# A change to a kernel

A Trainium2 kernel in raw Bass. Each change is traced through the code before it is run; then its result is given, and at the end why.

## The inputs

From the reference program:

~~~python
D_MODEL = 1024
BATCH = 1
SEQ = 512
DEPTH = 1
HEAD_DIM = 64
N_HEADS_A = 8
N_KV_A = 2
GROUP_A = N_HEADS_A // N_KV_A
N_HEADS_B = 8
WINDOW = 128
WIN_BLOCK = 128
T5_BUCKETS = 32
T5_MAX_DIST = 128
GRID_W = 64
NA_ROWS = 8
NA_COLS = 16
PEER_HEADS = 8
PEER_KEYS = 128
N_EXPERTS = PEER_KEYS * PEER_KEYS
PEER_QDIM = 256
PEER_HALF = PEER_QDIM // 2
PEER_TOPK = 16
PEER_CHUNK = 128
EPS = 1e-6
NEG = -1e30
W_QA = N_HEADS_A * HEAD_DIM
W_KVA = N_KV_A * HEAD_DIM
W_B = N_HEADS_B * HEAD_DIM
D_MIX = W_QA + W_B
D_IN = W_QA + 2 * W_KVA + 3 * W_B
IN_SPLITS = [W_QA, W_QA + W_KVA, W_QA + 2 * W_KVA, W_QA + 2 * W_KVA + W_B, W_QA + 2 * W_KVA + 2 * W_B]
A_Q_HEADS = 8
A_KV_HEADS = 2
A_GROUP = A_Q_HEADS // A_KV_HEADS
B_HEADS = 4
B_V_DIM = 2 * HEAD_DIM
A_Q = A_Q_HEADS * HEAD_DIM
A_KV = A_KV_HEADS * HEAD_DIM
B_QK = B_HEADS * 2 * HEAD_DIM
B_V = B_HEADS * B_V_DIM
MIX_WIDTH = A_Q + B_V
IN_WIDTH = A_Q + 2 * A_KV + 2 * B_QK + B_V
D_FF = 4 * D_MODEL
ROPE_THETA = 10000.0
def setup_inputs(seed=0):
    out = dict(first_inputs(seed))
    for name, value in second_inputs(seed + 1).items():
        if name != "x":
            out[name + "_2"] = value
    return out
def setup_inputs(seed=0):
    import zlib
    import numpy as np
    out = dict(_drawn_inputs(seed))
    spreads = {}
    factors = {'norm1_g': 4.501,
     'sink_a': 8.0,
     'out_norm_a': 4.168,
     'out_norm_b': 4.125,
     'a_q_norm_g_2': 8.0,
     'a_k_norm_g_2': 8.0,
     'b_q_norm_g_2': 5.29,
     'b_k_norm_g_2': 7.051,
     'lambda_q1_2': 5.926,
     'lambda_k1_2': 4.593,
     'lambda_q2_2': 4.564,
     'lambda_k2_2': 8.0}
    for name, (base, spread) in spreads.items():
        noise = np.random.default_rng([zlib.crc32(name.encode()), seed]).standard_normal(out[name].shape)
        drawn = base * np.exp(spread * noise) if base else spread * noise
        out[name] = __import__('jax').numpy.asarray(drawn.astype(out[name].dtype))
    for name, factor in factors.items():
        out[name] = (out[name] * factor).astype(out[name].dtype)
    return out
~~~

## The kernel

This version passes the check below. Parts that the changes do not touch are left out, as marked.

~~~python
from contextlib import ExitStack
import numpy as np
import concourse.bass as bass
from concourse import mybir
F32 = mybir.dt.float32
U32 = mybir.dt.uint32
BF16 = mybir.dt.bfloat16
F32R = mybir.dt.float32r
ALU = mybir.AluOpType
ACT = mybir.ActivationFunctionType
AX = mybir.AxisListType
D = 1024
S = 512
NT = 4
KB = 256
EPS = 1e-6
NEG = -1e30
LOW = -3.0e38
RING = 6
D_FF = 4096
LAMBDA_INIT = 0.8 - 0.6 * 1.0
class Lane:
    def __init__(self, sem, eng, serial=False):
        self.sem = sem
        self.eng = eng
        self.serial = serial
        self.count = 0
        self.waited = {}
    def wait(self, *tokens):
        for token in tokens:
            if token is None:
                continue
            if isinstance(token, list):
                self.wait(*token)
                continue
            sem, value = token
            if self.waited.get(sem.name, 0) < value:
                self.waited[sem.name] = value
                if self.eng is not None:
                    self.eng.wait_ge(sem, value)
    def do(self, fn, *waits, apart=False):
        self.wait(*waits)
        if self.serial and self.count and not apart:
            self.wait((self.sem, self.count))
        self.count += 1
        if self.eng is not None:
            fn(self.eng).then_inc(self.sem, 1)
        return (self.sem, self.count)
    def quiet(self, fn, *waits):
        self.wait(*waits)
        if self.eng is not None:
            fn(self.eng)
class Landing:
    def __init__(self, sem):
        self.sem = sem
        self.count = 0
    def load(self, lane, out, in_, *waits):
        lane.wait(*waits)
        self.count += 16
        if lane.eng is not None:
            lane.eng.dma_start(out, in_).then_inc(self.sem, 16)
        return (self.sem, self.count)
    def gather(self, lane, out, table, idx, *waits):
        lane.wait(*waits)
        self.count += 16
        if lane.eng is not None:
            lane.eng.indirect_dma_start(out, None, table, bass.IndirectOffsetOnAxis(ap=idx, axis=0)).then_inc(self.sem, 16)
        return (self.sem, self.count)
class Bank:
    def __init__(self, t):
        self.t = t
        self.drained = []
        self.held = False
N_DMA_SEMS = 64
PARTS = [(kb, 16) for kb in (36, 52, 92, 180)] + [(kb, 8) for kb in (60, 68, 76, 84, 92, 100, 108, 116, 124, 164, 172, 180, 188)]
def block_program(nc, a, out):
    with ExitStack() as ctx:
        sems = {n: ctx.enter_context(nc.semaphore(n)) for n in ("pe", "act", "dve", "pool")}
        dma_sems = [ctx.enter_context(nc.semaphore(f"dma{n}")) for n in range(N_DMA_SEMS)]
        parts = {}
        for kb, size in PARTS:
            with nc.sbuf_tensor(f"before{kb}_{size}", [128, kb * KB], F32):
                with nc.sbuf_tensor(f"part{kb}_{size}", [128, size * KB], F32R) as t:
                    parts[kb, size] = t[:, :]
        arena_t = ctx.enter_context(nc.sbuf_tensor("arena", [128, 196 * KB], F32))
        smalls_t = ctx.enter_context(nc.sbuf_tensor("smalls", [128, 8 * KB + 128], F32))
        uint_t = ctx.enter_context(nc.sbuf_tensor("uint", [128, 768], U32))
        psum = [ctx.enter_context(nc.psum_tensor(f"bank{n}", [128, 512], F32)) for n in range(8)]
        mem = (sems, dma_sems, arena_t[:, :], parts, smalls_t[:, :], uint_t[:, :], psum)
        block = ctx.enter_context(nc.Block())
        @block.sync
        def _(e):
            plan(a, out, mem, "sp", e)
        @block.scalar
        def _(e):
            plan(a, out, mem, "act", e)
        @block.vector
        def _(e):
            plan(a, out, mem, "dve", e)
        @block.gpsimd
        def _(e):
            plan(a, out, mem, "pool", e)
        @block.tensor
        def _(e):
            plan(a, out, mem, "pe", e)
def plan(a, out, mem, live, eng):
# ... lines 107 to 111 left out
    sp = Lane(None, eng if live == "sp" else None)
    names = [0]
    def landing():
        names[0] += 1
        return Landing(dma_sems[names[0] - 1])
    def at(kb, words):
        lo = int(kb * KB)
        return arena[:, lo:lo + words]
    banks = [Bank(t) for t in psum]
    turn = [0]
    def bank(among=(2, 3, 4, 5, 6, 7)):
        while True:
            turn[0] += 1
            b = banks[among[turn[0] % len(among)]]
            if not b.held:
                return b
    def hold():
        b = bank()
        b.held = True
        return b
    def release(b, t):
        b.held = False
        b.drained = [t]
    x = at(0, 4096).rearrange("p (i d) -> p i d", i=NT)
    slot = [at(16 + 4 * n, 1024) for n in range(5)]
    w_raw = [at(36 + 8 * n, 2048) for n in range(3)]
    ada_w = [at(108 + 8 * n, 2048).rearrange("p (k n) -> p k n", k=8) for n in range(8)]
    qz = at(124, 16 * 512).rearrange("p (m z t) -> p m z t", m=8, z=2)
    kT = at(156, 5 * 512).rearrange("p (m t) -> p m t", m=5)
    v1 = at(166, 4 * 640).rearrange("p (i n) -> p i n", i=NT)
    hT = [parts[kb, 16].rearrange("p (k t) -> p k t", k=8) for kb in (92, 180)]
# ... lines 143 to 145 left out
    keysT = [at(84, 1024), at(104, 1024)]
    o = at(180, 4096).rearrange("p (i d) -> p i d", i=NT)
    prob = [at(108 + 2 * n, 512) for n in range(4)]
    probT = [at(116 + 2 * n, 512).rearrange("p (k q) -> p k q", k=4) for n in range(3)]
# ... lines 150 to 159 left out
    used = [0]
    def small(words):
        lo = used[0]
        used[0] += words
        assert used[0] <= 8 * KB + 128
        return smalls[:, lo:lo + words]
    ident = small(128)
    eps = small(1)
    one = small(128)
    brow = [at(176 + n, 256) if n < 4 else at(24 + n, 256) for n in range(8)]
    c_col = small(8)
    c_tmp = small(8)
    sink = small(8)
    gain_o = small(8)
    stats = small(64)
    mx = small(64).rearrange("p (i h) -> p i h", i=NT)
    nm = small(64).rearrange("p (i h) -> p i h", i=NT)
    rs = small(64).rearrange("p (i h) -> p i h", i=NT)
    iota = small(16)
    gate_w = [small(128) for _ in range(2)]
    z = small(128)
    zg = small(128)
    diag = [at(16 + 0.5 * n, 128) for n in range(3)]
    top_i = uint[:, 0:256]
    top_c = uint[:, 256:384]
    tmp_u = uint[:, 384:512]
    idx = [uint[:, 512:640], uint[:, 640:768]]
    l_const = landing()
    l_x = [landing() for _ in range(NT)]
    l_c = landing()
    t_c = l_c.load(sp, c_col, a["c"])
    t_x = [l_x[i].load(sp, x[:, i, :], a["x"][128 * i:128 * i + 128, :]) for i in range(NT)]
    l_g1 = landing()
    t_g1 = l_g1.load(sp, slot[0], a["norm1_g"].partition_broadcast(128))
    l_const.load(act, ident, a["ident"])
    l_const.load(act, iota, a["iota"].partition_broadcast(128))
    l_const.load(act, sink, a["sink"].partition_broadcast(128))
    t_const = l_const.load(act, gain_o, a["gain_o"])
    t_ones = [dve.do(lambda e: e.memset(one, 1.0)), dve.do(lambda e: e.memset(eps, EPS))]
    t = act.do(lambda e: e.activation(c_tmp, c_col, ACT.Exp, scale=-1.0), t_c)
    t = dve.do(lambda e: e.tensor_scalar(c_tmp, c_tmp, 1.0, None, ALU.add), t, t_c)
    t = dve.do(lambda e: e.reciprocal(c_tmp, c_tmp), t)
    t_cs = dve.do(lambda e: e.tensor_tensor(c_tmp, c_tmp, c_col, ALU.mult), t)
    l_ada = [landing() for _ in range(8)]
    l_brow = [landing() for _ in range(8)]
    l_win = [landing() for _ in range(3)]
    ada_read = [None] * 8
    landed = {}
    def ada_place(n):
        return n if n < 8 else n % 2
    def load_ada(n):
        s = ada_place(n)
        cols = slice(256 * n, 256 * n + 256)
        tw = l_ada[s].load(sp, ada_w[s], a["w_ada"][:, cols].rearrange("(k p) n -> p k n", p=128), ada_read[s])
        tb = l_brow[s].load(sp, brow[s][0:1, :], a["b_ada"][:, cols], ada_read[s])
        landed[n] = [tw, tb]
    ada_sum = [at(32 + n, 256) for n in range(2)]
    sum_read = [None, None]
    summed = {}
    def ada_columns(n):
        s, v = ada_place(n), ada_sum[n % 2]
        t = dve.do(lambda e: e.tensor_scalar(v, ada_w[s][:, 0, :], c_tmp[:, 0:1], None, ALU.mult), landed[n], t_cs, sum_read[n % 2])
        for k in range(1, 8):
            t = dve.do(lambda e: e.scalar_tensor_tensor(v, ada_w[s][:, k, :], c_tmp[:, k:k + 1], v, ALU.mult, ALU.add), t)
        ada_read[s] = summed[n] = dve.do(lambda e: e.tensor_tensor(v[0:1, :], v[0:1, :], brow[s][0:1, :], ALU.add), t)
    def ada_total(n):
        b = bank()
        sum_read[n % 2] = pe.do(lambda e: e.matmul(b.t[:, 0:256], one, ada_sum[n % 2], start=True, stop=True),
                                summed[n], t_ones, b.drained)
        return b, sum_read[n % 2]
    def shift_chunk(n, dst, free):
        b, t = ada_total(n)
        b.drained = [act.do(lambda e: e.activation(dst, b.t[:, 0:256], ACT.Copy), t, free)]
        return b.drained[0]
    def scale_chunk(n, gain, free):
        b, t = ada_total(n)
        b.drained = [dve.do(lambda e: e.scalar_tensor_tensor(gain, b.t[:, 0:256], 1.0, gain, ALU.add, ALU.mult), t, free)]
        return b.drained[0]
    H = [slice(0, 512), slice(512, 1024)]
    Q = [slice(256 * n, 256 * n + 256) for n in range(4)]
    for n in range(8):
        load_ada(n)
    win_v = a["w_in"].rearrange("(k p) n -> p k n", p=128)
    raw_read = [None] * 3
    win_land = {}
    def load_win(c):
        if c < 9:
            win_land[c] = l_win[c % 3].load(sp, w_raw[c % 3].rearrange("p (k n) -> p k n", k=8),
                                            win_v[:, :, 256 * c:256 * c + 256], raw_read[c % 3])
    for c in range(3):
        load_win(c)
    t_ada = []
    for n in range(9):
        if n < 8:
            ada_columns(n)
        if n > 0:
            t_ada.append(shift_chunk(n - 1, slot[1][:, Q[n - 1]], None) if n < 5 else scale_chunk(n - 1, slot[0][:, Q[n - 5]], t_g1))
    ada_first = list(ada_read)
    load_ada(8)
    load_ada(9)
    def inverse_rms(ss, width, *waits):
        t = act.do(lambda e: e.activation(ss, ss, ACT.Sqrt, bias=eps, scale=1.0 / width), t_ones, *waits)
        return dve.do(lambda e: e.reciprocal(ss, ss), t)
    def inverse_rms_steps(ss, width, *waits):
        t = act.do(lambda e: e.activation(ss, ss, ACT.Sqrt, bias=eps, scale=1.0 / width), t_ones, *waits)
        yield
        return dve.do(lambda e: e.reciprocal(ss, ss), t)
    def sum_squares(src, scratch, dst, *waits):
        return act.do(lambda e: e.activation(scratch, src, ACT.Square, accum_out=dst), *waits)
    ss1 = stats[:, 0:4]
    for i in range(NT):
        t = sum_squares(x[:, i, :], slot[2], ss1[:, i:i + 1], t_x[i])
    t_r1 = inverse_rms(ss1, D, t)
    def transpose_blocks(src, n, copy_to, waits, lanes):
        done = []
        for f in range(0, n, 4):
            b = bank()
            m = min(4, n - f)
            for q in range(m):
                fn = lambda e, q=q: e.transpose(b.t[:, 128 * q:128 * q + 128], src[:, 128 * (f + q):128 * (f + q) + 128], ident)
                if q < m - 1:
                    pe.quiet(fn, waits, t_const, b.drained)
                else:
                    t = pe.do(fn, waits, t_const, b.drained)
            view = b.t[:, 0:128 * m].rearrange("p (k q) -> p k q", k=m)
            b.drained = [copy_to(f, m, view, t, lanes[(f // 4) % len(lanes)])]
            done += b.drained
        return done
    def copy(lane, dst, src, *waits):
        if lane is act:
            return act.do(lambda e: e.activation(dst, src, ACT.Copy), *waits)
        return dve.do(lambda e: e.tensor_copy(dst, src), *waits)
    def split(hi, lo, src, *waits, lane=dve):
        t = act.do(lambda e: e.activation(hi, src, ACT.Copy), *waits)
        return lane.do(lambda e: e.tensor_tensor(lo, src, hi.bitcast(F32), ALU.subtract), t, *waits)
    def product(out_ap, lhs, rhs, first, last_, waits, tell=False):
        pe.quiet(lambda e: e.matmul(out_ap, lhs[0], rhs[0], start=first, stop=False), waits)
        pe.quiet(lambda e: e.matmul(out_ap, lhs[0], rhs[1], start=False, stop=False))
        fn = lambda e: e.matmul(out_ap, lhs[1], rhs[0], start=False, stop=last_)
        if last_ or tell:
            return pe.do(fn)
        pe.quiet(fn)
    hn = [slot[2], at(172, 1024)]
    t_hn_read = [None, None]
    t_hT = []
    for i in range(NT):
        dst = hn[i % 2]
        t = dve.do(lambda e, i=i, dst=dst: e.scalar_tensor_tensor(dst, x[:, i, :], ss1[:, i:i + 1], slot[0], ALU.mult, ALU.mult),
                   t_r1, t_ada, t_x[i], t_hn_read[i % 2])
        t = dve.do(lambda e, dst=dst: e.tensor_tensor(dst, dst, slot[1], ALU.add), t)
        t_norm1 = t
        cols = slice(128 * i, 128 * i + 128)
        tt = transpose_blocks(dst, 8, lambda f, m, view, t, lane: split(
            hT[0][:, f:f + m, cols], hT[1][:, f:f + m, cols], view, t), [t], [act])
        t_hn_read[i % 2] = (pe.sem, pe.count)
        t_hT += tt
    t_zero = [pool.do(lambda e: e.memset(qz[64:128, :, 0, :], 0.0), ada_first), pool.do(lambda e: e.memset(qz[0:64, :, 1, :], 0.0))]
    l_g2 = landing()
    t_g2 = l_g2.load(sp, slot[0], a["norm2_g"].partition_broadcast(128), t_norm1)
    targets = [(slot[2], t_hn_read), (slot[1], t_norm1), (slot[0], t_g2), (slot[3], ada_first)]
    t_mod = [[], [], [], []]
    rest = list(range(8, 24))
    def begin_ada():
        if rest:
            n = rest[0]
            ada_columns(n)
            if n + 2 < 24:
                load_ada(n + 2)
    def end_ada():
        if rest:
            n = rest.pop(0)
            which = (n - 8) // 4
            dst, free = targets[which]
            fn = scale_chunk if which == 2 else shift_chunk
            t_mod[which].append(fn(n, dst[:, Q[n % 4]], free))
    t_q, t_k = [None] * 8, [None] * 5
    w_hi = [parts[60 + 8 * n, 8] for n in range(2)]
    w_lo = [parts[76 + 8 * n, 8] for n in range(2)]
    t_win, win_read = {}, [None] * 2
    def split_win(c):
        if c < 9:
            t_win[c] = raw_read[c % 3] = split(w_hi[c % 2], w_lo[c % 2], w_raw[c % 3], win_land[c], win_read[c % 2], lane=pool)
            load_win(c + 3)
    split_win(0)
    for c in range(9):
        split_win(c + 1)
        wv = [w[c % 2].rearrange("p (k n) -> p k n", k=8) for w in (w_hi, w_lo)]
        for m in (2 * c, 2 * c + 1):
            begin_ada()
            if m < 13:
                b = bank()
                for k in range(8):
                    t = product(b.t[:, :], [w[:, k, 128 * (m % 2):128 * (m % 2) + 128] for w in wv], [h[:, k, :] for h in hT],
                                k == 0, k == 7, [t_win[c], t_hT, b.drained])
                if m < 4 or 5 <= m < 9:
                    n = m if m < 4 else m - 1
                    act.do(lambda e: e.activation(qz[0:64, n, 0, :], b.t[0:64, :], ACT.Copy, scale=0.125), t, t_zero, ada_first)
                    t_q[n] = act.do(lambda e: e.activation(qz[64:128, n, 1, :], b.t[64:128, :], ACT.Copy, scale=0.125))
                    b.drained = [t_q[n]]
                else:
                    n = 0 if m == 4 else m - 8
                    t_k[n] = copy(dve, kT[:, n, :], b.t[:, :], t, t_hn_read, ada_first)
                    b.drained = [t_k[n]]
            else:
                lo, wd, tiles = (128, 128, range(NT)) if m == 13 else (0, 256, (0, 1) if m % 2 == 0 else (2, 3))
                dst = 0 if m == 13 else 128 + 256 * (c - 7)
                for i in tiles:
                    b = bank()
                    for k in range(8):
                        t = product(b.t[:, 0:wd], [h[:, k, 128 * i:128 * i + 128] for h in hT], [w[:, k, lo:lo + wd] for w in wv],
                                    k == 0, k == 7, [t_win[c], t_hT, b.drained])
                    t_v = copy(act, v1[:, i, dst:dst + wd], b.t[:, 0:wd], t, t_hn_read, ada_first)
                    b.drained = [t_v]
            end_ada()
        win_read[c % 2] = (pe.sem, pe.count)
    t_proj = (pe.sem, pe.count)
    assert not rest
    t_ada_read = ada_read + sum_read
    t_gate1, t_shift2, t_scale2, t_gate2 = t_mod
    l_wout, l_ba, l_keys = landing(), landing(), landing()
    t_ba = l_ba.load(sp, bias_a, a["bias_a"].rearrange("h p j -> p h j"), t_proj)
    t_wout = l_wout.load(act, w_out, a["w_out"].rearrange("(k p) n -> p k n", p=128), t_proj)
    l_bb = [landing() for _ in range(4)]
    bb_read = [None] * 4
    n_prob, n_probT = 4, 3
# ... lines 385 to 387 left out
    t_o = {}
    units = [(i, g, h) for i in range(NT) for g in (0, 1) for h in range(8)]
    def att_scores(u):
        i, g, h = units[u]
        lo, hi = (max(0, i - 1), min(NT - 1, i + 1)) if g == 0 else (0, NT - 1)
        nk = hi - lo + 1
        if g == 0:
            m, km, par = h % 4, 0, h // 4
            j0 = 128 * (lo - i + 1)
            bias, landed_b = bias_a[:, h, j0:j0 + 128 * nk], t_ba
        else:
            m, km, par = 4 + h // 2, 1 + h // 2, h % 2
            s = h % 4
            landed_b = l_bb[s].load(sp, bias_b[s], a["bias_b"][h, 128 * i:128 * i + 128, :], bb_read[s], t_proj)
            bias = bias_b[s]
        b = bank()
        t = pe.do(lambda e: e.matmul(b.t[:, 0:128 * nk], qz[:, m, par, 128 * i:128 * i + 128],
                                     kT[:, km, 128 * lo:128 * hi + 128], start=True, stop=True),
                  t_q[m], t_k[km], t_zero, b.drained)
        P = prob[u % n_prob][:, 0:128 * nk]
        c = 8 * g + h
        first = sink[:, h:h + 1] if g == 0 else LOW
        t = dve.do(lambda e: e.tensor_tensor_reduce(out=P, in0=b.t[:, 0:128 * nk], in1=bias, scale=1.0, scalar=first,
                                                    op0=ALU.add, op1=ALU.max, accum_out=mx[:, i, c:c + 1]),
                   t, landed_b, t_const, prob_read[u % n_prob])
        b.drained = [t]
        if g == 1:
            bb_read[s] = t
        t = dve.do(lambda e: e.tensor_scalar(nm[:, i, c:c + 1], mx[:, i, c:c + 1], -1.0, None, ALU.mult), t)
        return act.do(lambda e: e.activation(P, P, ACT.Exp, bias=nm[:, i, c:c + 1], accum_out=rs[:, i, c:c + 1]), t)
    def att_transpose(u, t):
        i, g, h = units[u]
        nk = (min(NT - 1, i + 1) - max(0, i - 1) + 1) if g == 0 else NT
        PT = probT[u % n_probT]
        tt = transpose_blocks(prob[u % n_prob], nk, lambda f, m, view, t, lane: copy(
            lane, PT[:, 0:m, :], view, t, probT_read[u % n_probT]), [t], [act if u % 2 else dve])
        prob_read[u % n_prob] = (pe.sem, pe.count)
        return tt
    def att_values(u, t):
        i, g, h = units[u]
        lo, hi = (max(0, i - 1), min(NT - 1, i + 1)) if g == 0 else (0, NT - 1)
        nk = hi - lo + 1
        if h == 0:
# ... lines 431 to 433 left out
        PT = probT[u % n_probT]
# ... lines 435 to 460 left out
    def sums(i):
        for g in (0, 1):
            t = sum_squares(o[:, i, 512 * g:512 * g + 512], junk[:, 0:512], ss_o[:, i, g:g + 1], t_o[i, g], t_proj)
        return t
    def mix(i, t_ro):
        for g in (0, 1):
            part = o[:, i, 512 * g:512 * g + 512]
            t = act.do(lambda e: e.activation(part, part, ACT.Copy, scale=ss_o[:, i, g:g + 1]), t_ro)
        mT = mixT[i % 2]
        def scaled(f, m, view, t, lane):
            gain = gain_o[:, f:f + m].unsqueeze(2).to_broadcast([128, m, 128])
            return dve.do(lambda e: e.tensor_tensor(mT[:, f:f + m, :], view, gain, ALU.mult), t, mixT_read[i % 2], t_const)
        mixed[i] = transpose_blocks(o[:, i, :], 8, scaled, [t], [dve]), (pe.sem, pe.count)
# ... lines 474 to 497 left out
    def outputs(tiles, t_ro):
        for i in tiles:
            if i not in mixed:
                mix(i, t_ro)
                yield
            if i + 1 in tiles:
                mix(i + 1, t_ro)
                yield
            yield from project_out(i)
    def inverse_rms_end(steps):
        try:
            next(steps)
        except StopIteration as end:
            return end.value
    prob_done, trans_done = {}, {}
    n_u = len(units)
# ... lines 514 to 529 left out
    t_att = (pe.sem, pe.count)
    l_wq = [landing() for _ in range(4)]
    wq_v = a["w_query"].rearrange("(k p) n -> p k n", p=128)
    t_wq = [l_wq[n].load(sp, w_q[:, :, 512 * n:512 * n + 512], wq_v[:, :, 512 * n:512 * n + 512], t_att) for n in range(4)]
    t_keys = [l_keys.load(sp, keysT[n], a["keysT"][:, 1024 * n:1024 * n + 1024], t_att, bb_read) for n in (0, 1)][-1]
    for _ in first_out:
        pass
    t_ro = inverse_rms_end(t_ro)
    other_out = outputs([2, 3], t_ro)
    h2T = at(172, 1024).rearrange("p (k q) -> p k q", k=8)
    top_v = small(256).rearrange("p (h b k) -> p h b k", h=8, b=2)
    top_f = small(256).rearrange("p (h b k) -> p h b k", h=8, b=2)
    top_s = small(128).rearrange("p (h k) -> p h k", h=8)
    ci_f = small(128)
    e_f = [small(128), small(128)]
    red = small(8)
    ti_v = top_i.rearrange("p (h b k) -> p h b k", h=8, b=2)
    tc_v = top_c.rearrange("p (h k) -> p h k", h=8)
    last = {"h2T": None, "score": None, "gate": [None, None]}
    ready = {}
    def top16(heads, t):
        t = [t] * len(heads)
        def each(fn):
            for n, head in enumerate(heads):
                t[n] = dve.do(lambda e: fn(e, *head), t[n], apart=n > 0)
        each(lambda e, src, v, ix: e.max(v[:, 0:8], src))
        yield
# ... lines 557 to 564 left out
    def choose(i, gathered):
        tt = transpose_blocks(h2[:, i, :], 8, lambda f, m, view, t, lane: copy(
            lane, h2T[:, f:f + m, :], view, t, last["h2T"], t_att), [t_h2[i]], [act])
        yield
        qT_read = [last["score"], last["score"]]
        t_best = []
        def best(n, t):
            for h in (2 * n, 2 * n + 1):
                for t_b in top16([(score[:, 256 * h + 128 * half:256 * h + 128 * half + 128], top_v[:, h, half, :],
                                   ti_v[:, h, half, :]) for half in (0, 1)], t):
                    yield
                t = t_b
            t_best.append(t)
# ... lines 578 to 701 left out
    def after_gather(i, t_acc, z_last):
        t2 = slot[1]
        for half in (0, 1):
            t = dve.do(lambda e, half=half: e.tensor_tensor(t2[:, H[half]], acc[half].t[:, :], slot[3][:, H[half]], ALU.mult), t_acc, t_gate2, last.get("t2"))
            acc[half].drained = [t]
        t = dve.do(lambda e: e.tensor_tensor(x[:, i, :], x[:, i, :], t2, ALU.add), t)
        yield
        ssf = stats[:, 16 + i:17 + i]
        ssa = stats[:, 20 + i:21 + i]
        t = sum_squares(x[:, i, :], t2, ssf, t)
        t = inverse_rms(ssf, D, t)
        t = dve.do(lambda e: e.scalar_tensor_tensor(x[:, i, :], x[:, i, :], ssf, slot[2], ALU.mult, ALU.mult), t, t_fg)
        yield
        t = sum_squares(x[:, i, :], t2, ssa, t)
        t = inverse_rms(ssa, D, t)
        t = last["gains"] = dve.do(lambda e: e.scalar_tensor_tensor(t2, x[:, i, :], ssa, slot[4], ALU.mult, ALU.mult), t, t_ag)
        yield
        t_hT2[i] = transpose_blocks(t2, 8, lambda f, m, view, t, lane: copy(
            lane, hT2[i][:, f:f + m, :], view, t, z_last), [t], [act])
        last["t2"] = (pe.sem, pe.count)
        yield
    def chain(*gens):
        for g in gens:
            yield from g
# ... lines 726 to 760 left out
    for i in range(NT):
        work = []
        if i > 0:
            work.append(after_gather(i - 1, t_acc, last["z"]))
        if i == 0:
            work += [rest_of_0, choose(1, None)]
        elif i < 3:
            work.append(choose(i + 1, last["idx_read"]))
        else:
            work += [project2(0), project2(1), project2(2)]
        t_acc = gather_tile(i, chain(*work))
        if i == 2:
            t_chosen = [t for pair in ready[3] for t in pair] + [last["h2T"]]
            w2_v = a["w_in_2"].rearrange("(k p) n -> p k n", p=128)
            t_win2 = [l_win2.load(sp, w_in2[k], w2_v[:, k, :], t_chosen) for k in range(8)][-1]
    qz2 = at(36, 16 * 512).rearrange("p (m z t) -> p m z t", m=8, z=2)
    kT2 = at(88, 5 * 512).rearrange("p (m t) -> p m t", m=5)
    sq = slot[4]
    gain = at(24, 1664)
    rope = at(100.5, 512).rearrange("p (i c d) -> p i c d", i=NT, c=2)
    rot = [at(186.5 + 2.5 * n, 640) for n in range(2)]
    lam_v = top_v.rearrange("p h b k -> p (h b k)")
    subln = e_f[0]
    l_b2 = landing()
    t_ring = [t_acc, last["z"]]
    t_projected = (pe.sem, pe.count)
    l_b2.load(sp, lam_v, a["lam"].partition_broadcast(128), t_chosen)
    l_b2.load(sp, subln, a["subln"].partition_broadcast(128), t_chosen)
    l_b2.load(sp, rope, a["rope"].rearrange("i p c d -> p i c d"), t_ring)
    t_zero2 = [pool.do(lambda e: e.memset(qz2[64:128, :, 0, :], 0.0), t_ring),
               pool.do(lambda e: e.memset(qz2[0:64, :, 1, :], 0.0), t_ring)]
    for _ in after_gather(3, t_acc, last["z"]):
        pass
    t_gathered = [t_acc, last["z"], last["t2"], t_chosen]
    t_b2 = l_b2.load(sp, gain, a["gain_qk"].partition_broadcast(128), last["gains"])
    lam = stats[:, 24:26]
    rr = small(26)
    t_qk2 = []
    t_rope = {}
    def head_norms(i):
        qk = rqk[i]
        qk3 = qk.rearrange("p (h d) -> p h d", d=64)
        for lo, hi in ((0, 16), (16, 26)):
            part = sq[:, 0:64 * (hi - lo)]
            t = act.do(lambda e: e.activation(part, qk[:, 64 * lo:64 * hi], ACT.Square), t_raw[i], last["gains"], (dve.sem, dve.count))
            yield
            t = dve.do(lambda e: e.tensor_reduce(rr[:, lo:hi], part.rearrange("p (h d) -> p h d", d=64), AX.X, ALU.add), t)
            yield
        t = inverse_rms(rr, 64, t)
        t = dve.do(lambda e: e.tensor_scalar(rr[:, 0:16], rr[:, 0:16], 0.125, None, ALU.mult), t)
        yield
        t = dve.do(lambda e: e.tensor_tensor(qk3, qk3, rr.unsqueeze(2).to_broadcast([128, 26, 64]), ALU.mult), t, t_raw[i])
        yield
        t = dve.do(lambda e: e.tensor_tensor(qk, qk, gain, ALU.mult), t, t_b2)
# ... lines 815 to 817 left out
        rb = rot[1].rearrange("p (h d) -> p h d", d=64)
        cos = rope[:, i, 0, :].unsqueeze(1).to_broadcast([128, 10, 64])
        t1 = dve.do(lambda e: e.tensor_tensor(ra, qa, cos, ALU.mult), t, t_projected)
        yield
        for part in range(4):
            d0, d1 = 16 * part, 16 * (part ^ 1)
            sin = rope[:, i, 1, d0:d0 + 16].unsqueeze(1).to_broadcast([128, 10, 16])
            t2 = dve.do(lambda e: e.tensor_tensor(rb[:, :, d0:d0 + 16], qa[:, :, d1:d1 + 16], sin, ALU.mult), t)
        t_rope[i] = dve.do(lambda e: e.tensor_tensor(qk[:, 512:1152], rot[0], rot[1], ALU.add), t1, t2)
        yield
    def place_heads(i):
        def place(f, m, view, t, lane):
            cols = slice(128 * i, 128 * i + 128)
            if f < 8:
                t1 = act.do(lambda e: e.activation(qz2[0:64, f:f + m, 0, cols], view[0:64], ACT.Copy), t, t_zero2)
                t2 = dve.do(lambda e: e.tensor_copy(qz2[64:128, f:f + m, 1, cols], view[64:128]), t, t_zero2)
                return [t1, t2]
            return copy(lane, kT2[:, f - 8:f - 8 + m, cols], view, t, t_ring)
        t_qk2.extend(transpose_blocks(rqk[i], 13, place, [t_rope[i]], [act, dve]))
    t_raw_free = t_gathered
    behind = chain(*[head_norms(i) for i in range(3)])
    for n, _ in enumerate(project2(3)):
        if n % 3 < 2:
            next(behind, None)
    t_proj2 = (pe.sem, pe.count)
# ... lines 843 to 846 left out
    for n in (0, 1):
        t = dve.do(lambda e, n=n: e.tensor_tensor_reduce(
            out=sq[:, 0:64], in0=lam_v[:, 128 * n:128 * n + 64], in1=lam_v[:, 128 * n + 64:128 * n + 128], scale=1.0, scalar=0.0,
            op0=ALU.mult, op1=ALU.add, accum_out=lam[:, n:n + 1]), t_b2)
    t = act.do(lambda e: e.activation(lam, lam, ACT.Exp), t)
    t = dve.do(lambda e: e.tensor_tensor(lam[:, 0:1], lam[:, 1:2], lam[:, 0:1], ALU.subtract), t)
    t_lam = dve.do(lambda e: e.tensor_scalar(lam[:, 0:1], lam[:, 0:1], -LAMBDA_INIT, None, ALU.add), t)
    neg_lam = lam[:, 0:1]
    for i in range(NT):
        place_heads(i)
    t_rot = (pe.sem, pe.count)
    w_out2 = at(108, 8192).rearrange("p (k n) -> p k n", k=8)
    bias2 = at(140, 4 * 896).rearrange("p (h j) -> p h j", h=4)
    l_wo2, l_bias2 = landing(), landing()
    t_bias2 = l_bias2.load(sp, bias2, a["bias_2"].rearrange("h p j -> p h j"), t_proj2)
    t_wo2 = l_wo2.load(sp, w_out2, a["w_out_2"].rearrange("(k p) n -> p k n", p=128), t_proj2)
    t_mg = l_mg.load(sp, slot[2], a["mlp_norm_g"].partition_broadcast(128), t_rot)
    o2 = at(180, 4096).rearrange("p (i d) -> p i d", i=NT)
    prob = [at(kb, 512) for kb in (154, 156, 158, 160, 176, 178)]
    probT = [at(162 + 2 * n, 512).rearrange("p (k q) -> p k q", k=4) for n in range(3)]
    mixT2 = [at(168 + 4 * n, 1024).rearrange("p (k q) -> p k q", k=8) for n in range(2)]
    prob_read = [t_proj2] * 6
    probT_read = [[t_proj2, t]] * 3
    units2 = [(i, g, h) for i in range(NT) for g in (0, 1) for h in range(8 if g == 0 else 4)]
    p_turn = [0]
    o2_bank = {}
    t_o2 = {}
    def scores2(u):
        i, g, h = units2[u]
        out_p = []
        for c in ((0,) if g == 0 else (0, 1)):
            s = p_turn[0] % 6
            p_turn[0] += 1
            P = prob[s]
            b = bank()
            if g == 0:
                m, km, par, col = 4 + h % 4, 0, h // 4, h
            else:
                m, km, par, col = h, 1 + h, c, 8 + 2 * h + c
            t = pe.do(lambda e: e.matmul(b.t[:, :], qz2[:, m, par, 128 * i:128 * i + 128], kT2[:, km, :], start=True, stop=True),
                      t_qk2, t_zero2, b.drained)
            m_c, n_c, r_c = mx[:, i, col:col + 1], nm[:, i, col:col + 1], rs[:, i, col:col + 1]
            if g == 0:
                t = dve.do(lambda e, b=b, m_c=m_c: e.tensor_reduce(m_c, b.t[:, :], AX.X, ALU.max), t)
                src = b.t[:, :]
            else:
                bias = bias2[:, h, 384 - 128 * i:896 - 128 * i]
                t = dve.do(lambda e, b=b, P=P, bias=bias, m_c=m_c: e.tensor_tensor_reduce(
                    out=P, in0=b.t[:, :], in1=bias, scale=1.0, scalar=LOW, op0=ALU.add, op1=ALU.max, accum_out=m_c), t, t_bias2, prob_read[s])
                b.drained = [t]
                src = P
            t = dve.do(lambda e, m_c=m_c, n_c=n_c: e.tensor_scalar(n_c, m_c, -1.0, None, ALU.mult), t)
            t = act.do(lambda e, P=P, src=src, n_c=n_c, r_c=r_c: e.activation(P, src, ACT.Exp, bias=n_c, accum_out=r_c), t, prob_read[s])
            if g == 0:
                b.drained = [t]
            out_p.append((s, r_c, t))
        if g == 1:
            (s0, r0, t0), (s1, r1, t1) = out_p
            t = dve.do(lambda e: e.reciprocal(r0, r0), t0)
            tq = dve.do(lambda e: e.reciprocal(r1, r1), t1)
            tq = dve.do(lambda e: e.tensor_scalar(r1, r1, neg_lam, None, ALU.mult), tq, t_lam)
            t = dve.do(lambda e: e.tensor_scalar(prob[s0], prob[s0], r0, None, ALU.mult), t)
            t = dve.do(lambda e: e.scalar_tensor_tensor(prob[s0], prob[s1], r1, prob[s0], ALU.mult, ALU.add), t, tq)
            prob_read[s1] = t
            return s0, t
        return out_p[0][0], out_p[0][2]
    def transpose2(u, st):
        s, t = st
        PT = probT[u % 3]
        tt = transpose_blocks(prob[s], 4, lambda f, m, view, t, lane: copy(
            lane, PT, view, t, probT_read[u % 3]), [t], [act if u % 2 else dve])
        prob_read[s] = (pe.sem, pe.count)
        return tt
    def values2(u, t, t_exp):
        i, g, h = units2[u]
        b = banks[g]
        wd = 64 if g == 0 else 128
        c0 = 64 * (h // 4) if g == 0 else 128 + 128 * h
        PT = probT[u % 3]
# ... lines 926 to 946 left out
    hn = [slot[1], slot[3], slot[4], slot[0]]
# ... lines 948 to 1009 left out
    def load_mlp(c):
        if c >= len(plan_mlp):
            return
        kind, half, n = plan_mlp[c]
        if kind == "up":
            dst, src = mlp_raw[c % 3].rearrange("p (k n) -> p k n", k=8), up_v[:, :, 256 * n:256 * n + 256]
        else:
            dst, src = mlp_raw[c % 3].rearrange("p (f n) -> p f n", f=4), down_v[:, 4 * n:4 * n + 4, H[half]]
        mlp_land[c] = l_mlp[c % 3].load(sp, dst, src, mlp_read[c % 3])
# ... lines 1019 to 1025 left out
    def turn3(i):
        cols = slice(128 * i, 128 * i + 128)
        t_hT3.extend(transpose_blocks(hn[i], 8, lambda f, m, view, t, lane: split(
            hT3[0][:, f:f + m, cols], hT3[1][:, f:f + m, cols], view, t, t_att2), [h3[i]], [act]))
    def split_chunk(c):
        t_split[c] = split(w_hi[c % 2], w_lo[c % 2], mlp_raw[c % 3], mlp_land[c], part_read[c % 2], t_rot)
        mlp_read[c % 3] = t_split[c]
        load_mlp(c + 3)
# ... lines 1034 to 1047 left out
    for g in (0, 1):
# ... lines 1049 to 1066 left out
        for half in (0, 1):
# ... lines 1068 to 1080 left out
            for i in range(NT):
# ... lines 1082 to 1084 left out
                if g == 1:
                    t_end = l_out.load(sp, out[128 * i:128 * i + 128, H[half]], x[:, i, H[half]], t)
    sp.wait(t_end)
def _bucket(rel):
    import math
    n = np.abs(rel)
    big = 8 + (np.log(np.maximum(n, 1).astype(np.float32) / np.float32(8)) / np.float32(math.log(16)) * np.float32(8)).astype(np.int32)
    return np.where(rel > 0, 16, 0) + np.where(n < 8, n, np.minimum(big, 15))
def _rope():
    half = 32
    t = np.arange(S)
    freq = (1.0 / (10000.0 ** (np.arange(0, half, 2, dtype=np.float32) / np.float32(half)))).astype(np.float32)
    ar = (t // 64).astype(np.float32)[:, None] * freq[None, :]
    ac = (t % 64).astype(np.float32)[:, None] * freq[None, :]
    cos = np.concatenate([np.cos(ar), np.cos(ar), np.cos(ac), np.cos(ac)], axis=1)
    sin = np.concatenate([-np.sin(ar), np.sin(ar), -np.sin(ac), np.sin(ac)], axis=1)
    return np.stack([cos, sin], axis=1).astype(np.float32).reshape(4, 128, 2, 64)
_PAIR = [64 * h + d for b in range(4) for h in (b, b + 4) for d in range(64)]
def _layout(i):
# ... lines 1104 to 1134 left out
    r["gain_qk"] = np.concatenate([np.tile(f[n][0], m) for n, m in (
# ... lines 1136 to 1142 left out
def kernel(**inputs):
    import concourse.bacc as _bacc
    from concourse.bass_utils import run_bass_kernel_spmd as _run
    nc = _bacc.Bacc("TRN2", target_bir_lowering=False, num_devices=1)
    arrays = _layout(inputs)
    aps = {n: nc.dram_tensor(f"in_{n}", v.shape, F32, kind="ExternalInput").ap() for n, v in arrays.items()}
    out = nc.dram_tensor("out_y", (S, D), F32, kind="ExternalOutput").ap()
    block_program(nc, aps, out)
    r = _run(nc, [{f"in_{n}": v for n, v in arrays.items()}], core_ids=[0])
    return r.results[0]["out_y"].reshape(1, S, D)
~~~

## The check

Each version is built for the chip and then run in the instruction-level simulator with its race detector on. The run must end, and the outputs must be finite and agree with the reference within bounds. A version can fail by a data race, a semaphore race, a deadlock, NaN or inf, wrong values, a read of memory that it has not written, or a refusal by the build. The simulator fills memory that was never written with NaN and refuses most reads of bytes that still belong to an earlier tile. The race detector takes semaphore waits and drains, with what follows from them, as order. Queue order serves between TensorE's matmuls and transposes, except in the row-tile case below; on another engine it does not order a compute instruction's write after an earlier compute instruction's read, whatever the distance. It also counts as data races, when nothing orders them, two engines on one PSUM bank and 32-partition quadrant, reads included; two matmuls from different row tiles of one tiling mode into one bank and quadrant; and two Pool instructions in which different Q7 cores both read or both write the same 16 partitions, the cores being counted from each operand's start partition. A wait on an engine's compute instruction covers its earlier compute instructions. Most reads of SBUF or PSUM bytes last written under another tensor's name are refused, padding included.

## Change 1, to the kernel above

~~~diff
--- before.py
+++ after.py
@@ -72,6 +72,8 @@
         self.drained = []
         self.held = False
 N_DMA_SEMS = 64
+ADA_PE = (1, 3, 5, 10, 11, 12, 13, 14, 15)
+ADA_LATE = ADA_PE[3:]
 PARTS = [(kb, 16) for kb in (36, 52, 92, 180)] + [(kb, 8) for kb in (60, 68, 76, 84, 92, 100, 108, 116, 124, 164, 172, 180, 188)]
 def block_program(nc, a, out):
     with ExitStack() as ctx:
@@ -169,6 +171,9 @@
     brow = [at(176 + n, 256) if n < 4 else at(24 + n, 256) for n in range(8)]
     c_col = small(8)
     c_tmp = small(8)
+    late = small(1024)
+    cb = late.rearrange("p (k n) -> p k n", k=8)
+    half_q, half_1 = small(2), small(2)
     sink = small(8)
     gain_o = small(8)
     stats = small(64)
@@ -195,18 +200,24 @@
     l_const.load(act, iota, a["iota"].partition_broadcast(128))
     l_const.load(act, sink, a["sink"].partition_broadcast(128))
     t_const = l_const.load(act, gain_o, a["gain_o"])
+    t_half = []
+    for column, value in ((half_q, 0.125), (half_1, 1.0)):
+        for n in (0, 1):
+            t_half.append(dve.do(lambda e: e.memset(column[64 * n:64 * n + 64, n:n + 1], value)))
+            t_half.append(dve.do(lambda e: e.memset(column[64 * n:64 * n + 64, 1 - n:2 - n], 0.0)))
     t_ones = [dve.do(lambda e: e.memset(one, 1.0)), dve.do(lambda e: e.memset(eps, EPS))]
     t = act.do(lambda e: e.activation(c_tmp, c_col, ACT.Exp, scale=-1.0), t_c)
     t = dve.do(lambda e: e.tensor_scalar(c_tmp, c_tmp, 1.0, None, ALU.add), t, t_c)
     t = dve.do(lambda e: e.reciprocal(c_tmp, c_tmp), t)
     t_cs = dve.do(lambda e: e.tensor_tensor(c_tmp, c_tmp, c_col, ALU.mult), t)
+    t_cb = dve.do(lambda e: e.tensor_copy(cb, c_tmp.unsqueeze(2).to_broadcast([128, 8, 128])), t_cs)
     l_ada = [landing() for _ in range(8)]
     l_brow = [landing() for _ in range(8)]
     l_win = [landing() for _ in range(3)]
     ada_read = [None] * 8
     landed = {}
     def ada_place(n):
-        return n if n < 8 else n % 2
+        return n % 8 if n < 16 else n % 2
     def load_ada(n):
         s = ada_place(n)
         cols = slice(256 * n, 256 * n + 256)
@@ -223,7 +234,13 @@
             t = dve.do(lambda e: e.scalar_tensor_tensor(v, ada_w[s][:, k, :], c_tmp[:, k:k + 1], v, ALU.mult, ALU.add), t)
         ada_read[s] = summed[n] = dve.do(lambda e: e.tensor_tensor(v[0:1, :], v[0:1, :], brow[s][0:1, :], ALU.add), t)
     def ada_total(n):
-        b = bank()
+        b, s = bank(), ada_place(n)
+        if n in ADA_PE:
+            for k in range(8):
+                pe.quiet(lambda e: e.matmul(b.t[:, 0:256], cb[:, k, :], ada_w[s][:, k, :], start=(k == 0), stop=False),
+                         t_cb, landed[n], b.drained)
+            ada_read[s] = pe.do(lambda e: e.matmul(b.t[:, 0:256], one[0:1, :], brow[s][0:1, :], start=False, stop=True), t_ones)
+            return b, ada_read[s]
         sum_read[n % 2] = pe.do(lambda e: e.matmul(b.t[:, 0:256], one, ada_sum[n % 2], start=True, stop=True),
                                 summed[n], t_ones, b.drained)
         return b, sum_read[n % 2]
@@ -250,13 +267,11 @@
         load_win(c)
     t_ada = []
     for n in range(9):
-        if n < 8:
+        if n < 8 and n not in ADA_PE:
             ada_columns(n)
         if n > 0:
             t_ada.append(shift_chunk(n - 1, slot[1][:, Q[n - 1]], None) if n < 5 else scale_chunk(n - 1, slot[0][:, Q[n - 5]], t_g1))
-    ada_first = list(ada_read)
-    load_ada(8)
-    load_ada(9)
+            load_ada(n + 7)
     def inverse_rms(ss, width, *waits):
         t = act.do(lambda e: e.activation(ss, ss, ACT.Sqrt, bias=eps, scale=1.0 / width), t_ones, *waits)
         return dve.do(lambda e: e.reciprocal(ss, ss), t)
@@ -299,67 +314,78 @@
         if last_ or tell:
             return pe.do(fn)
         pe.quiet(fn)
-    hn = [slot[2], at(172, 1024)]
-    t_hn_read = [None, None]
-    t_hT = []
-    for i in range(NT):
-        dst = hn[i % 2]
-        t = dve.do(lambda e, i=i, dst=dst: e.scalar_tensor_tensor(dst, x[:, i, :], ss1[:, i:i + 1], slot[0], ALU.mult, ALU.mult),
-                   t_r1, t_ada, t_x[i], t_hn_read[i % 2])
-        t = dve.do(lambda e, dst=dst: e.tensor_tensor(dst, dst, slot[1], ALU.add), t)
-        t_norm1 = t
-        cols = slice(128 * i, 128 * i + 128)
-        tt = transpose_blocks(dst, 8, lambda f, m, view, t, lane: split(
-            hT[0][:, f:f + m, cols], hT[1][:, f:f + m, cols], view, t), [t], [act])
-        t_hn_read[i % 2] = (pe.sem, pe.count)
-        t_hT += tt
-    t_zero = [pool.do(lambda e: e.memset(qz[64:128, :, 0, :], 0.0), ada_first), pool.do(lambda e: e.memset(qz[0:64, :, 1, :], 0.0))]
-    l_g2 = landing()
-    t_g2 = l_g2.load(sp, slot[0], a["norm2_g"].partition_broadcast(128), t_norm1)
-    targets = [(slot[2], t_hn_read), (slot[1], t_norm1), (slot[0], t_g2), (slot[3], ada_first)]
-    t_mod = [[], [], [], []]
-    rest = list(range(8, 24))
-    def begin_ada():
-        if rest:
-            n = rest[0]
-            ada_columns(n)
-            if n + 2 < 24:
-                load_ada(n + 2)
-    def end_ada():
-        if rest:
-            n = rest.pop(0)
-            which = (n - 8) // 4
-            dst, free = targets[which]
-            fn = scale_chunk if which == 2 else shift_chunk
-            t_mod[which].append(fn(n, dst[:, Q[n % 4]], free))
-    t_q, t_k = [None] * 8, [None] * 5
     w_hi = [parts[60 + 8 * n, 8] for n in range(2)]
     w_lo = [parts[76 + 8 * n, 8] for n in range(2)]
     t_win, win_read = {}, [None] * 2
     def split_win(c):
         if c < 9:
             t_win[c] = raw_read[c % 3] = split(w_hi[c % 2], w_lo[c % 2], w_raw[c % 3], win_land[c], win_read[c % 2], lane=pool)
-            load_win(c + 3)
     split_win(0)
+    hn = [slot[2], at(172, 1024)]
+    t_hn_read = [None, None]
+    t_hT, t_hn = [], {}
+    for i in range(NT + 1):
+        if i < NT:
+            dst = hn[i % 2]
+            t = dve.do(lambda e: e.scalar_tensor_tensor(dst, x[:, i, :], ss1[:, i:i + 1], slot[0], ALU.mult, ALU.mult),
+                       t_r1, t_ada, t_x[i], t_hn_read[i % 2])
+            t_norm1 = t_hn[i] = dve.do(lambda e: e.tensor_tensor(dst, dst, slot[1], ALU.add), t)
+        if i > 0:
+            cols = slice(128 * i - 128, 128 * i)
+            t_hT += transpose_blocks(hn[(i - 1) % 2], 8, lambda f, m, view, t, lane: split(
+                hT[0][:, f:f + m, cols], hT[1][:, f:f + m, cols], view, t), [t_hn[i - 1]], [act])
+            t_hn_read[(i - 1) % 2] = (pe.sem, pe.count)
+    l_g2 = landing()
+    t_g2 = l_g2.load(sp, slot[0], a["norm2_g"].partition_broadcast(128), t_norm1)
+    t_mod = [[], [], [], []]
+    split_win(1)
+    rest = [n for n in range(8, 24) if n not in ADA_LATE]
+    def begin_ada():
+        if rest:
+            ada_columns(rest[0])
+    def end_ada(n=None):
+        if n is None:
+            if not rest:
+                return
+            n = rest.pop(0)
+        which = (n - 8) // 4
+        dst, free = ((slot[2], t_hn_read), (slot[1], t_norm1), (slot[0], t_g2), (slot[3], t_ada))[which]
+        fn = scale_chunk if which == 2 else shift_chunk
+        t_mod[which].append(fn(n, dst[:, Q[n % 4]], free))
+        following = n + 8 if n < 10 else n + 2 if n >= 16 else 24
+        if following < 24:
+            load_ada(following)
+    t_q, t_k = [None] * 8, [None] * 5
+    full = {}
+    def drain(m):
+        b, t = full.pop(m)
+        if m < 4 or 5 <= m < 9:
+            n = m if m < 4 else m - 1
+            act.do(lambda e: e.activation(qz[:, n, 0, :], b.t[:, :], ACT.Copy, scale=half_q[:, 0:1]), t, t_half, ada_read[2:8])
+            t_q[n] = act.do(lambda e: e.activation(qz[:, n, 1, :], b.t[:, :], ACT.Copy, scale=half_q[:, 1:2]))
+            release(b, t_q[n])
+        else:
+            n = 0 if m == 4 else m - 8
+            t_k[n] = copy(dve, kT[:, n, :], b.t[:, :], t, t_hn_read, ada_read[2:8])
+            release(b, t_k[n])
     for c in range(9):
-        split_win(c + 1)
+        if c > 0:
+            split_win(c + 1)
         wv = [w[c % 2].rearrange("p (k n) -> p k n", k=8) for w in (w_hi, w_lo)]
         for m in (2 * c, 2 * c + 1):
             begin_ada()
             if m < 13:
-                b = bank()
+                b = hold()
                 for k in range(8):
                     t = product(b.t[:, :], [w[:, k, 128 * (m % 2):128 * (m % 2) + 128] for w in wv], [h[:, k, :] for h in hT],
                                 k == 0, k == 7, [t_win[c], t_hT, b.drained])
-                if m < 4 or 5 <= m < 9:
-                    n = m if m < 4 else m - 1
-                    act.do(lambda e: e.activation(qz[0:64, n, 0, :], b.t[0:64, :], ACT.Copy, scale=0.125), t, t_zero, ada_first)
-                    t_q[n] = act.do(lambda e: e.activation(qz[64:128, n, 1, :], b.t[64:128, :], ACT.Copy, scale=0.125))
-                    b.drained = [t_q[n]]
-                else:
-                    n = 0 if m == 4 else m - 8
-                    t_k[n] = copy(dve, kT[:, n, :], b.t[:, :], t, t_hn_read, ada_first)
-                    b.drained = [t_k[n]]
+                full[m] = b, t
+                if m == 1:
+                    for n in ADA_LATE:
+                        end_ada(n)
+                    drain(0)
+                if m > 0:
+                    drain(m)
             else:
                 lo, wd, tiles = (128, 128, range(NT)) if m == 13 else (0, 256, (0, 1) if m % 2 == 0 else (2, 3))
                 dst = 0 if m == 13 else 128 + 256 * (c - 7)
@@ -368,9 +394,11 @@
                     for k in range(8):
                         t = product(b.t[:, 0:wd], [h[:, k, 128 * i:128 * i + 128] for h in hT], [w[:, k, lo:lo + wd] for w in wv],
                                     k == 0, k == 7, [t_win[c], t_hT, b.drained])
-                    t_v = copy(act, v1[:, i, dst:dst + wd], b.t[:, 0:wd], t, t_hn_read, ada_first)
+                    t_v = copy(act, v1[:, i, dst:dst + wd], b.t[:, 0:wd], t, t_hn_read, ada_read[2:8])
                     b.drained = [t_v]
             end_ada()
+            if m % 2 == 0:
+                load_win(c + 3)
         win_read[c % 2] = (pe.sem, pe.count)
     t_proj = (pe.sem, pe.count)
     assert not rest
@@ -403,7 +431,7 @@
         b = bank()
         t = pe.do(lambda e: e.matmul(b.t[:, 0:128 * nk], qz[:, m, par, 128 * i:128 * i + 128],
                                      kT[:, km, 128 * lo:128 * hi + 128], start=True, stop=True),
-                  t_q[m], t_k[km], t_zero, b.drained)
+                  t_q[m], t_k[km], b.drained)
         P = prob[u % n_prob][:, 0:128 * nk]
         c = 8 * g + h
         first = sink[:, h:h + 1] if g == 0 else LOW
@@ -537,11 +565,11 @@
     t_ro = inverse_rms_end(t_ro)
     other_out = outputs([2, 3], t_ro)
     h2T = at(172, 1024).rearrange("p (k q) -> p k q", k=8)
-    top_v = small(256).rearrange("p (h b k) -> p h b k", h=8, b=2)
-    top_f = small(256).rearrange("p (h b k) -> p h b k", h=8, b=2)
-    top_s = small(128).rearrange("p (h k) -> p h k", h=8)
-    ci_f = small(128)
-    e_f = [small(128), small(128)]
+    top_v = late[:, 0:256].rearrange("p (h b k) -> p h b k", h=8, b=2)
+    top_f = late[:, 256:512].rearrange("p (h b k) -> p h b k", h=8, b=2)
+    top_s = late[:, 512:640].rearrange("p (h k) -> p h k", h=8)
+    ci_f = late[:, 640:768]
+    e_f = [late[:, 768:896], late[:, 896:1024]]
     red = small(8)
     ti_v = top_i.rearrange("p (h b k) -> p h b k", h=8, b=2)
     tc_v = top_c.rearrange("p (h k) -> p h k", h=8)
@@ -787,8 +815,6 @@
     l_b2.load(sp, lam_v, a["lam"].partition_broadcast(128), t_chosen)
     l_b2.load(sp, subln, a["subln"].partition_broadcast(128), t_chosen)
     l_b2.load(sp, rope, a["rope"].rearrange("i p c d -> p i c d"), t_ring)
-    t_zero2 = [pool.do(lambda e: e.memset(qz2[64:128, :, 0, :], 0.0), t_ring),
-               pool.do(lambda e: e.memset(qz2[0:64, :, 1, :], 0.0), t_ring)]
     for _ in after_gather(3, t_acc, last["z"]):
         pass
     t_gathered = [t_acc, last["z"], last["t2"], t_chosen]
@@ -829,8 +855,8 @@
         def place(f, m, view, t, lane):
             cols = slice(128 * i, 128 * i + 128)
             if f < 8:
-                t1 = act.do(lambda e: e.activation(qz2[0:64, f:f + m, 0, cols], view[0:64], ACT.Copy), t, t_zero2)
-                t2 = dve.do(lambda e: e.tensor_copy(qz2[64:128, f:f + m, 1, cols], view[64:128]), t, t_zero2)
+                t1 = act.do(lambda e: e.activation(qz2[:, f:f + m, 0, cols], view, ACT.Copy, scale=half_1[:, 0:1]), t, t_half, t_ring)
+                t2 = dve.do(lambda e: e.tensor_scalar(qz2[:, f:f + m, 1, cols], view, half_1[:, 1:2], None, ALU.mult), t, t_half, t_ring)
                 return [t1, t2]
             return copy(lane, kT2[:, f - 8:f - 8 + m, cols], view, t, t_ring)
         t_qk2.extend(transpose_blocks(rqk[i], 13, place, [t_rope[i]], [act, dve]))
@@ -884,7 +910,7 @@
             else:
                 m, km, par, col = h, 1 + h, c, 8 + 2 * h + c
             t = pe.do(lambda e: e.matmul(b.t[:, :], qz2[:, m, par, 128 * i:128 * i + 128], kT2[:, km, :], start=True, stop=True),
-                      t_qk2, t_zero2, b.drained)
+                      t_qk2, b.drained)
             m_c, n_c, r_c = mx[:, i, col:col + 1], nm[:, i, col:col + 1], rs[:, i, col:col + 1]
             if g == 0:
                 t = dve.do(lambda e, b=b, m_c=m_c: e.tensor_reduce(m_c, b.t[:, :], AX.X, ALU.max), t)
~~~

### Trace

1. The diff, hunk by hunk.
- New constants `ADA_PE`, `ADA_LATE = (10..15)`.
- `late = small(1024)` viewed as `cb`; `half_q`, `half_1` of 2 words each.
- Eight DVE memsets `t_half`; DVE broadcast copy `t_cb` into `cb`.
- `ada_place` becomes `n % 8` below 16.
- `ada_total` gains a TensorE path: 8 matmuls plus one K=1 bias matmul into `b.t[:, 0:256]`.
- First loop skips `ada_columns` for 1, 3, 5 and issues `load_ada(8..15)`; `ada_first` goes.
- `split_win` loses `load_win`; the hn loop is pipelined; `t_zero` goes; `drain`, `hold`, `release` are used.
- `top_v`, `top_f`, `top_s`, `ci_f`, `e_f` move into `late`.
- `t_zero2` goes; `place` reads the whole `view` on ACT and on DVE.

2. Space in `smalls`. The five moved names held 256+256+128+128+256 = 1024 words, the size of `late`. Growth is 4 words. Printed sum before: 128+1+128+32+64+192+16+256+256 = 1073, plus 1024, 8 and 26 = 2131. Now 2135 against 2176. Calls to `small` in left-out lines cannot be counted, so 41 words of margin remain on the printed lines.

3. Mask columns. `column[64n:64n+64, n]` gets the value and `column[64n:64n+64, 1-n]` gets 0. All four cells of each column are written, starting at partition 0 or 64. Column 0 keeps partitions 0-63, column 1 keeps 64-127, matching the old `qz[0:64, n, 0]` and `qz[64:128, n, 1]`. Finite PSUM times 0 gives 0, so both `qz` and `qz2` are fully written. `drain` and `place` wait on `t_half`.

4. TensorE path of `ada_total`. `cb[p,k,m] = c_tmp[p,k]`, so the eight matmuls sum `c[p,k]*W[p,k,:]` onto all 128 output partitions, `start` only at k=0. The bias matmul with `one[0:1, :]` adds `brow` once. Operands are fp32 SBUF on both sides, output 256 fp32 columns in one bank. Waits: `t_cb`, `landed[n]`, `b.drained`, `t_ones`. Is the K=1 matmul a row-tile conflict? It starts at partition 0 like the K=128 ones and belongs to another tiling mode; the check counts different row tiles of one mode. Queue order covers it.

5. First loop and reloads. Trip n runs chunk n-1, then `load_ada(n+7)` into slot (n+7)%8 = n-1, waiting `ada_read[n-1]`. n=1: slot 0, token from `ada_columns(0)`. n=2: slot 1, PE token set by `ada_total(1)`. n=8: slot 7, DVE token. `l_ada[s]` gets its second increment only after the reader that waited for 16, so no mixed count. `ada_sum[0]` serves 0, 2, 4, 6 with `sum_read[0]` set one trip earlier each time; `ada_sum[1]` first serves 7. Closed.

6. The `rest` list is 8, 9, 16..23, one per m = 0..9. `end_ada(8)` loads 16 into slot 0, `end_ada(9)` loads 17 into slot 1, 16 loads 18, up to 21 loading 23. Each waits on the `ada_read` of the `ada_columns` just run. Chunks 10-15 run at m=1 from slots 2-7, `following` = 24, no load. `rest` is empty after m=9, so the assert holds.

7. `qz` over `ada_w`. `qz` spans 124-156 KB, `kT` 156-166, `v1` 166-176; slots 2-7 span 124-172. Does a drain write before chunks 10-15 are read? `drain(0)` is deferred until after the `ADA_LATE` loop and waits `ada_read[2:8]`, which are then the PE tokens of 10-15. `v1` over `hn[1]` at 172 waits `t_hn_read`. `brow[0..7]` lie at 176-180 and 28-32, outside these. Banks for m=0 and 1 stay held, four others rotate, `release` sets `drained`.

8. `w_raw` reloads. `load_win(c+3)` now runs at m=2c and waits `raw_read[c%3]`. c=0: token of `split_win(0)`. c=1: `split_win(2)` sets index 2, index 1 is still `split_win(1)`. c=2: `split_win(3)` finds `win_land[3]` from m=0. c=5 loads 8, needed at c=7. `split_win(c+1)` waits `win_read[(c+1)%2]` from trip c-1. On SP the order is load 16, win 3, load 17, load 18, win 4, each wait met by work traced earlier, so no cycle forms.

9. Pipelined hn loop. Trip i=2 writes `hn[0]` waiting `t_hn_read[0]`, set at the end of trip 1; trip 3 likewise for `hn[1]`. Trip 4 transposes tile 3. Lambdas run at once inside `do`, so dropped defaults are harmless.

10. `late` reuse. `cb` is last read by PE at chunk 15. `top16` and its companions write much later; their waits are left out. On printed lines DVE waits in `att_scores` on later PE tokens, which cover chunk 15. The tensor name stays `smalls`.

11. `place`, f = 0 and 4. `transpose_blocks` takes one bank, writes four blocks, and yields PE token `t`. Then
`t1 = act.do(... view, ACT.Copy, scale=half_1[:, 0:1]), t, t_half, t_ring)` and
`t2 = dve.do(... view, half_1[:, 1:2] ...), t, t_half, t_ring)`.
Before, ACT read `view[0:64]` (quadrants 0, 1) and DVE read `view[64:128]` (quadrants 2, 3). Now both read partitions 0-127 of the same bank. Does `t2` wait on `t1`? Its list holds `t` (PE, earlier than `t1`), `t_half` (DVE, from the start) and `t_ring = [t_acc, last["z"]]`, made before `place_heads`. DVE's serial wait is on its own semaphore only. Does `t1` wait on `t2`? `t2` does not exist when `t1` is traced. Nothing orders the two. The Trainium skill, "PSUM — Partial Sum Buffer", states that a ScalarE read beside a VectorE read on one bank and quadrant collides, and the check counts this, reads included. It occurs at i=0, f=0, and again for all 8 groups (4 tiles, f = 0 and 4).

12. Remaining places. In `drain` both reads of the bank are on ACT and the `kT` copy alone on DVE, so no second conflict. `t_zero2` carried `t_ring`; both writers of `qz2` now wait on it. `scores2` waits `t_qk2`, which holds `[t1, t2]`. `att_scores` waits `t_q[m]`, the later ACT instruction, covering both halves.

13. Weighing. Steps 3-10 close on printed waits. The space margin of step 2 depends on unseen lines, but the growth is only 4 words. Step 11 is unordered on every schedule, since no semaphore joins the two readers. The forecast is a data race: a PSUM bank conflict between ACT and DVE in `place_heads(0)`.

Verdict before the run: it fails with a data race (chance of passing: 4 in 100).

### Result

The version failed with a data race.

~~~text
PsumBankConflict: PSUM bank conflict (core 0): DVE READ(bank4) and the earlier Activation READ(bank4) both use PSUM bank 4, partitions 0-31, and nothing orders them: the earlier instruction is Activation instruction #838 and engine DVE is only synchronized with Activation instructions through #837.
Prior Instruction I-2782 : ACT Activation wait:S[act]>=830 out=[dt.float32@arena_set+9216:[[50176, 128], [1024, 4], [1, 128]]] in=[dt.float32@bank4_set:[[512, 128], [1, 512]], 0, dt.float32@smalls_set+1299:[[2176, 128], [1, 1]], 0] func=ActivationFunctionType.Copy  update:S[act]++1
Current Instruction I-9323 : DVE TensorScalarPtr wait:S[dve]>=2129 out=[dt.float32@arena_set+9728:[[50176, 128], [1024, 4], [1, 128]]] in=[dt.float32@bank4_set:[[512, 128], [1, 512]], dt.float32@smalls_set+1300:[[2176, 128], [1, 1]]] op0=AluOpType.mult reverse0=False op1=AluOpType.bypass reverse1=False apply_transpose=False is_tensor_scalar_addr=False is_scalar_tensor_tensor=False is_tensor_tensor_scan=False negate_second_output=False  update:S[dve]++1
~~~

## Trying a fix

Step 11 of the trace found this fault. The message's Activation #838 (`t1`, arena word 9216, mask 1299) and the DVE read (`t2`, word 9728, mask 1300) are the tile 0, `f` = 0 pair on bank 4. A repair has to make `t2` wait for `t1`, at both values of `f`.

~~~diff
--- before.py
+++ after.py
@@ -857,5 +857,5 @@
             if f < 8:
                 t1 = act.do(lambda e: e.activation(qz2[:, f:f + m, 0, cols], view, ACT.Copy, scale=half_1[:, 0:1]), t, t_half, t_ring)
-                t2 = dve.do(lambda e: e.tensor_scalar(qz2[:, f:f + m, 1, cols], view, half_1[:, 1:2], None, ALU.mult), t, t_half, t_ring)
+                t2 = dve.do(lambda e: e.tensor_scalar(qz2[:, f:f + m, 1, cols], view, half_1[:, 1:2], None, ALU.mult), t1, t, t_half, t_ring)
                 return [t1, t2]
             return copy(lane, kT2[:, f - 8:f - 8 + m, cols], view, t, t_ring)
~~~

The wait on `t1` puts the DVE read after the ACT read of the same bank in all eight groups, and `[t1, t2]` still guards the next writer of the bank. `t1` waits on no DVE work traced later, so no cycle forms. No count or space total changes. The run stopped at the first conflict, so a later fault in left-out lines could still show, but every other touched wait closes on the printed lines. Chance of passing: 90 in 100.

The patched version passed the check.

The run confirms that the patched version is free of this conflict and passes the whole check; it was not run on a chip. The patch cures the fault. It gives up the overlap of the ACT and DVE reads in `place`; `t` beside `t1` adds no order. The statement that a repair "has to make `t2` wait for `t1`" is too strict: a wait of `t1` on `t2`, or both reads on one engine, would also remove the conflict. The forecast's "every other touched wait closes on the printed lines" is too strong: step 10 says of the writes into `late` that "their waits are left out".

## Why change 1 failed

The rule comes from the check and from the Trainium skill, "PSUM — Partial Sum Buffer": two engines must not use one bank and 32-partition quadrant at once, reads included. Before the change the two readers had no wait between them either; disjoint quadrants protected them, `view[0:64]` on ACT and `view[64:128]` on DVE.

On a chip the harm comes when the reads overlap: that page reports a `PSUM_COLLISION` error and wrong data for colliding readers.

The trace in hindsight. The forecast before the run was right, and step 11 decided it. Step 2's count on the printed lines holds too: 2131 words before, 2135 after, 41 left of 2176.

Steps 2 and 10 rested partly on left-out lines. The patched version differs from the failing one in one wait list, so its pass shows that in the simulator the `smalls` space, the reuse of `late` and the K=1 bias matmul of step 4 hold. The trace named no second fault, and none showed.

To carry over. When a change makes two engines' accesses to one PSUM bank, reads included, share a 32-partition quadrant, check that waits, direct or through other instructions, order one access after the other; a shared wait on the producing TensorE instruction does not order two readers.
